# A change to a kernel

A Trainium2 kernel in Tile. Each change is traced through the code before it is run; then its result is given, and at the end why.

## The inputs

From the reference program:

~~~python
D_MODEL = 1024
BATCH = 1
SEQ = 256
DEPTH = 1
DEC_BATCH = 8
DEC_SEQ = 8
PAST_LEN = 2048
PAGE_SIZE = 128
D_FF = 2816
D_INNER = 2 * D_MODEL
M_HEADDIM = 64
M_HEADS = D_INNER // M_HEADDIM
M_GROUPS = 4
M_HPG = M_HEADS // M_GROUPS
D_STATE = 128
D_CONV = 4
CONV_DIM = D_INNER + 2 * M_GROUPS * D_STATE
SSD_CHUNK = 128
HEAD_DIM = 64
Q_HEADS = D_MODEL // HEAD_DIM
KV_HEADS = 4
Q_PER_KV = Q_HEADS // KV_HEADS
D_ATTN = Q_HEADS * HEAD_DIM
CMP_BLOCK = 32
CMP_HIDDEN = 2 * HEAD_DIM
SEL_BLOCK = 64
SEL_TOPK = 16
WINDOW = 512
Q_BLOCK = 16
NUM_BUCKETS = 32
MAX_DISTANCE = 2048
EPS = 1e-6
PROJ_SIZES = (D_INNER, CONV_DIM, M_HEADS, D_ATTN, 6 * KV_HEADS * HEAD_DIM, 3 * Q_HEADS, 2 * D_MODEL)
D_PROJ = sum(PROJ_SIZES)
kernel_name = 'hybrid_ssd_nsa_macaron_step'
~~~

The reference program's inputs, by name, type and shape:

~~~text
x_prompt: float32 [1, 256, 1024]
x_sample: float32 [8, 8, 1024]
cache_kv: float32 [1, 160, 128, 4, 4, 64]
cache_win: float32 [1, 8, 512, 2, 4, 64]
state_ssm: float32 [1, 8, 32, 64, 128]
state_conv: float32 [1, 8, 3, 3072]
page_table: int32 [8, 16]
rel_bias: float32 [32, 16]
ffn1_norm: float32 [1, 1024]
ffn1_w_in: float32 [1, 1024, 5632]
ffn1_w_out: float32 [1, 2816, 1024]
mix_norm: float32 [1, 1024]
w_in_proj: float32 [1, 1024, 9808]
conv_w: float32 [1, 4, 3072]
conv_b: float32 [1, 3072]
dt_bias: float32 [1, 32]
a_log: float32 [1, 32]
d_skip: float32 [1, 32]
ssm_norm: float32 [1, 2048]
qk_norm: float32 [1, 4, 64]
cmp_pe: float32 [1, 2, 32, 64]
cmp_w1: float32 [1, 2, 32, 64, 128]
cmp_w2: float32 [1, 2, 128, 64]
w_branch_ssm: float32 [1, 2048, 1024]
w_branch_attn: float32 [1, 1024, 1024]
w_out: float32 [1, 1024, 1024]
ffn2_norm: float32 [1, 1024]
ffn2_w_in: float32 [1, 1024, 5632]
ffn2_w_out: float32 [1, 2816, 1024]
~~~

## The kernel

This version passes the check below. Parts that the changes do not touch are left out, as marked.

~~~python
from contextlib import ExitStack
import numpy as np
import concourse.bass as bass
import concourse.tile as tile
from concourse import mybir
from concourse.bass import ds
from concourse._compat import with_exitstack
F32 = mybir.dt.float32
F32R = mybir.dt.float32r
BF16 = mybir.dt.bfloat16
I32 = mybir.dt.int32
AF = mybir.ActivationFunctionType
ALU = mybir.AluOpType
AX = mybir.AxisListType
PSUM = bass.MemoryType.PSUM
DRAM = bass.MemoryType.DRAM
D = 1024
LP = 256
NB = 8
T = 8
NT = LP + NB * T
FF = 2816
KF = FF // 128
PAST = 2048
NPG = 16
EPS = 1e-6
BIG = 2.0 ** 100
TINY = 1.17549435e-38
NBK = 32
MAXD = 2048
TL = 2120
DC = 2055
P_N1, P_NM, P_N2, P_CW, P_CB, P_SN, P_DS, P_QN, P_DTB, P_AL, P_PE, P_W2, P_QR = (
    0, 8, 16, 24, 120, 144, 160, 176, 180, 181, 182, 214, 342)
P_END = 406
_C = {}
# ... lines 37 to 41 left out
C_KEEP = _C["flip"][0]
C_END = _off
def _qh(h2, hp, g):
    return (h2 + 2 * hp) * 4 + g
def constants():
    c = np.zeros((128, C_END), np.float32)
    def put(name, a):
        o, w = _C[name]
        c[: a.shape[0], o : o + w] = a.reshape(a.shape[0], w)
# ... lines 51 to 87 left out
    return c, oh, np.tile(um, (128, 1))
PROJ_Q, PROJ_X, PROJ_Z, PROJ_M = 0, 21, 45, 61
MG = 12
XBC_RUN = [i for q in range(4) for i in (4 * q, 4 * q + 1, 4 * q + 2, 4 * q + 3, 16 + q, 20 + q)]
PROJ_RUN = [12] + list(range(12)) + [17, 18, 19, 20, 13, 14, 15, 16] + [PROJ_X + i for i in XBC_RUN] + [PROJ_M + i for i in range(MG)] + [PROJ_Z + i for i in range(16)] + [PROJ_M + i for i in range(MG, 16)]
POOL = (0, 1, 0, 1, 0, 1, 0, 1)
CG = 2
RATE = (0.56, 1.0, 1.0, 1.0, 1.1, 1.1, 1.0)
IDLE = "idle"
class Sched:
    def __init__(self):
        self.q, self.credit, self.rate, self.later = [], 0.0, 1.0, []
    def add(self, *gens):
        self.q += gens
    def defer(self, n, f):
        self.later.append([n, f])
    def flush(self):
        while self.later:
            self.later.pop(0)[1]()
    def step(self):
        for _ in range(len(self.q)):
            s = self.q.pop(0)
            r = next(s, StopIteration)
            if r is not StopIteration:
                self.q.append(s)
                if r is not IDLE:
                    return
    def tick(self):
        for x in self.later:
            x[0] -= 1
        while self.later and self.later[0][0] <= 0:
            self.later.pop(0)[1]()
        self.credit += self.rate
        while self.credit >= 1.0:
            self.credit -= 1.0
            self.step()
        if not self.q:
            self.credit = 0.0
    def drain(self):
        while self.q:
            self.step()
def chain(*gens):
    for x in gens:
        yield from x
# ... lines 132 to 144 left out
def wait(n):
    for _ in range(n):
        yield
@with_exitstack
def step_kernel(ctx, tc, I, O):
# ... lines 150 to 152 left out
    S = Sched()
    cp = ctx.enter_context(tc.tile_pool(name="cp", bufs=1))
    hp_ = ctx.enter_context(tc.tile_pool(name="hp", bufs=1))
    wp = ctx.enter_context(tc.tile_pool(name="wp", bufs=2))
    tp = ctx.enter_context(tc.tile_pool(name="tp", bufs=2))
    ps = ctx.enter_context(tc.tile_pool(name="ps", bufs=2, space=PSUM))
    dp = ctx.enter_context(tc.tile_pool(name="dp", bufs=1, space=DRAM))
    def bank(tag, shape=(128, 512)):
        bufs = dict(pd=3, sc=2, pt=2, po=1)[tag]
        t = ps.tile([128, 512], F32, tag=tag, bufs=bufs, name=f"ps_{tag}")[: shape[0], : int(np.prod(shape[1:]))]
        if len(shape) == 3:
            t = t.rearrange("p (a b) -> p a b", a=shape[1])
        elif len(shape) == 4:
            t = t.rearrange("p (a b c) -> p a b c", a=shape[1], b=shape[2])
        return t
    par = cp.tile([128, P_END], F32, name="par")
    con = cp.tile([128, C_KEEP], F32, name="con")
    pt = cp.tile([1, 128], I32, name="pt")
    ones = cp.tile([128, 128], F32, name="ones")
    g.memset(ones, 1.0)
    def C(name, rows=slice(0, 128)):
        o, w = _C[name]
        return con[rows, o : o + w]
    ident = C("id")
    trev = dp.tile([16, TL], F32, name="trev")
    ascr = dp.tile([2, 32, NT], F32, name="ascr")
    xsp = dp.tile([128, 8, NT], F32, name="xsp")
    def gcopy(out, src):
        g.tensor_scalar(out, src, 1.0, 0.0, op0=ALU.mult, op1=ALU.add)
    def flat(t):
        return t.rearrange("p a b -> p (a b)")
    def rsqrt(out, src, scale, shape, pool, tag, tmp=None):
        if tmp is None:
            x = pool.tile(shape, F32, tag=tag + "x", name=tag + "x", bufs=1)
            t = pool.tile(shape, F32, tag=tag + "t", name=tag + "t", bufs=1)
# ... lines 188 to 192 left out
        for _ in range(3):
            v.tensor_tensor(t, out, out, op=ALU.mult)
            v.scalar_tensor_tensor(t, t, -0.5, x, op0=ALU.mult, op1=ALU.mult)
            v.scalar_tensor_tensor(out, t, 1.5, out, op0=ALU.add, op1=ALU.mult)
    def split(hi, lo, src, eh="a"):
        if eh == "a":
            a.copy(hi, src)
        else:
            gcopy(hi, src)
        v.tensor_tensor(lo, src, hi, op=ALU.subtract)
    def twice(out, src, idn):
        for r in range(2):
            pe.matmul(out[64 * r : 64 * r + 64], src, idn, start=True, stop=True)
    blocks = []
    def add_blocks(ap, kt):
        out = []
        for k in range(0, kt, 8):
            n = min(8, kt - k)
            out.append((len(blocks), n))
            blocks.append((ap[:, 128 * k : 128 * (k + n)], n))
        return out
# ... lines 214 to 224 left out
    NRAW, SA = 2, 2
    def w_load():
        i = st["load"]
        if i < len(blocks):
            ap, n = blocks[i]
            r = wp.tile([128, 1024], F32, tag="raw", bufs=NRAW, name="wraw")
            sp.dma_start(r[:, : n * 128], ap)
            st["raw"][i] = r
            st["load"] += 1
    def w_hi():
        i = st["split"]
        if i < len(blocks):
            n = blocks[i][1] * 128
            h = wp.tile([128, 1024], F32R, tag="wh", bufs=SA + 1, name="wh")
            a.copy(h[:, :n], st["raw"][i][:, :n])
            st["hl"][i] = [h, None]
            st["split"] += 1
    def w_lo():
        i = st["split"] - 1
        if i in st["raw"]:
            n = blocks[i][1] * 128
            l = wp.tile([128, 1024], F32R, tag="wl", bufs=SA + 1, name="wl")
            v.tensor_tensor(l[:, :n], st["raw"].pop(i)[:, :n], st["hl"][i][0][:, :n], op=ALU.subtract)
            st["hl"][i][1] = l
            w_load()
    def w_ready(i):
        while st["split"] <= min(i, len(blocks) - 1):
            w_hi()
            w_lo()
    def dense(unit, xh, xl, out, cut=2):
        k0, K = 0, sum(n for _, n in unit)
        for i, n in unit:
# ... lines 257 to 270 left out
    class Squares:
        def __init__(self, n, delay=0):
            self.n, self.i, self.delay = n, 0, delay
        def square(self, x):
            if self.i == 0:
                self.acc = self.last = tp.tile([128, NT], F32, tag="sqa", bufs=1, name="sqa")
            else:
                self.last = tp.tile([128, NT], F32, tag="sq", name="sq")
            a.activation(self.last, x, AF.Square)
            self.i += 1
        def gather(self, e):
            if 1 < self.i < self.n:
                e.tensor_tensor(self.acc, self.acc, self.last, op=ALU.add)
        def add(self, x):
            self.square(x)
            self.gather(g)
            if self.i == self.n:
                S.defer(self.delay, self.sums)
        def add_all(self, x, t):
            for h in range(2):
                a.activation(t[:, 4 * h : 4 * h + 4, :], x[:, 4 * h : 4 * h + 4, :], AF.Square)
            for n in (4, 2):
                g.tensor_tensor(t[:, 0:n, :], t[:, 0:n, :], t[:, n : 2 * n, :], op=ALU.add)
            self.acc, self.last = t[:, 0, :], t[:, 1, :]
            S.defer(self.delay, self.sums)
        def sums(self):
            self.col = bank("pt", (128, 3))
            for i in range(3):
                n = 128 if i < 2 else 64
                for s in (self.acc, self.last):
                    pe.matmul(self.col[:n, i : i + 1], s[:, 128 * i : 128 * i + n], ones[:, 0:1], start=s is self.acc,
                              stop=s is self.last)
        def roots(self, rs, scale=1.0 / D):
            cs = tp.tile([128, 3], F32, tag="ncol", bufs=1, name="ncol")
            v.memset(cs, 1.0)
            v.tensor_copy(cs[:, 0:2], self.col[:, 0:2])
            v.tensor_copy(cs[:64, 2:3], self.col[:64, 2:3])
            rsqrt(rs, cs, scale, [128, 3], tp, "nr")
    def spread_rows(bc, rs):
        for i in range(3):
            n = 128 if i < 2 else 64
            pe.matmul(bc[:, 128 * i : 128 * i + n], rs[:n, i : i + 1].to_broadcast([n, 128]), ident[:n, :n],
                      start=True, stop=True)
    def norm_pre(x, k, gcol, hh, hl):
        h = tp.tile([128, NT], F32, tag="hf", name="hf")
        v.tensor_scalar(h, x[:, k, :], par[:, gcol + k : gcol + k + 1], None, op0=ALU.mult)
        split(hh[:, k, :], hl[:, k, :], h)
    def norm_scale(sq, pool):
        rsb = pool.tile([128, NT], F32, name="rsb")
        rs = tp.tile([128, 3], F32, tag="nrs", bufs=1, name="nrs")
        def spread():
            bc = bank("pt", (128, NT))
            spread_rows(bc, rs)
            a.copy(rsb, bc)
        S.defer(sq.delay + 1, lambda: sq.roots(rs))
        S.defer(sq.delay + 6, spread)
        return rsb
    def norm_apply(x, sq, gcol, hh, hl, fill=0):
# ... lines 329 to 331 left out
        rs = tp.tile([128, 3], F32, tag="nrs", bufs=1, name="nrs")
# ... lines 333 to 338 left out
        for k in range(9):
            if k < 8:
                h = tp.tile([128, NT], F32, tag="hf", name="hf")
# ... lines 342 to 347 left out
        def __init__(self, t0, n0, t1):
            self.t0, self.n0, self.t1 = t0, n0, t1
        def __getitem__(self, key):
            p, k, f = key
            return self.t0[p, k, f] if k < self.n0 else self.t1[p, k - self.n0, f]
    def ffn(win, wout, hh, hl, rsb, pool, evac):
        ax = hp_.tile([128, 24, NT], F32R, tag="Ax", name="ah")
        ah = ax[:, 0:KF, :]
        al0 = hp_.tile([128, 16, NT], F32R, tag="Az", name="al0")
        al1 = pool.tile([128, KF - 18, NT], F32R, tag="al1", name="al1")
        al = Cat(al0, 16, Cat(al1, KF - 18, ax[:, KF:, :]))
        def gate(s, pg):
            v.tensor_tensor(s, pg, rsb, op=ALU.mult)
            a.activation(s, s, AF.Silu)
        def product(m, s, pu):
            f = tp.tile([128, NT], F32, tag="hf", name="ff")
            v.tensor_tensor(f, s, pu, op=ALU.mult)
            v.tensor_tensor(f, f, rsb, op=ALU.mult)
            split(ah[:, m, :], al[:, m, :], f, "g")
        first = None
        for m in range(KF):
            s = tp.tile([128, NT], F32, tag="sg", name="sg")
# ... lines 370 to 388 left out
    fp = f1.enter_context(tc.tile_pool(name="fp", bufs=1))
    x = fp.tile([128, 8, NT], F32, tag="x", name="x")
# ... lines 391 to 401 left out
    kcv = hp_.tile([128, 8 * NT], F32, tag="OT", name="kcv")
    kT, vc = (kcv[:, 1024 * i : 1024 * i + 1024].rearrange("p (b f) -> p b f", b=NB) for i in range(2))
    kraw = kT.rearrange("p b (a d) -> p b a d", a=2)
    kss = cp.tile([128, NB, 2], F32, name="kss")
    krs = cp.tile([128, NB, 2], F32, name="krs")
    pew = cp.tile([128, 2], F32, name="pew")
    rel = fp.tile([NBK + 1, 16], F32, name="rel")
    held, LAG = [], 1
    raws, parts, w1q, loaded = {}, {}, [None] * 4, []
    free = [fp.tile([128, 2048], F32, name=f"pg{i}") for i in range(4)]
    def take(key, n):
        raws[key] = free.pop(0)
        return raws[key].rearrange("p (n f) -> p n f", n=n)
    def release(*keys):
        for k in keys:
            held.append([LAG, raws.pop(k)])
    def load_w1(c):
        sp.dma_start(take(("w", c), 16), I["w1c"][:, c])
    def page(s, half):
        return raws[s, half].rearrange("p (g f) -> p g f", g=8)
    def w1raw(c):
        return raws["w", c].rearrange("p (j f) -> p j f", j=16)
    def split_w1(c, q):
        t = w1raw(c)[:, 4 * q : 4 * q + 4, :]
        w1q[q] = [fp.tile([128, 4, 128], F32R, tag=f"w1{x}{q}", name=f"w1{x}{q}") for x in "hl"]
        split(*w1q[q], t)
    def load_pages(s, half, i):
        c, b = divmod(s, NB)
        if i == 0:
            take((s, half), 8)
        e = (sp, g)[POOL[i]]
        r = e.value_load(pt[0:1, 16 * b + 8 * half + i : 16 * b + 8 * half + i + 1], min_val=0, max_val=159)
        e.dma_start(page(s, half)[:, i, :], I["cache"][ds(r, 1), :, 256 * c : 256 * c + 256].rearrange("o p f -> p (o f)"))
    def split_hi(s, q):
        h = fp.tile([128, 16, 64], F32R, tag="pgh", bufs=2, name="pgh")
        for half in range(2):
            a.copy(h[:, 8 * half : 8 * half + 8, :], page(s, half)[:, :, 64 * q : 64 * q + 64])
        parts[s, q] = [h]
    def split_lo(s, q):
        l = fp.tile([128, 16, 64], F32R, tag="pgl", bufs=2, name="pgl")
        h = parts[s, q][0]
        for half in range(2):
            v.tensor_tensor(l[:, 8 * half : 8 * half + 8, :], page(s, half)[:, :, 64 * q : 64 * q + 64],
                            h[:, 8 * half : 8 * half + 8, :], op=ALU.subtract)
        parts[s, q].append(l)
        if q == 3:
            release((s, 0), (s, 1))
    NS = 2 * NB
# ... lines 450 to 463 left out
    def positions(c):
        p = bank("po", (128, 1))
        for j in range(16):
            o = P_PE + 16 * c + j
            pe.matmul(p, w1raw(c)[:, j, :], par[:, o : o + 1], start=j == 0, stop=j == 15)
        v.tensor_copy(pew[:, c : c + 1], p)
        release(("w", c))
    def cmp_stream():
        loads = loader()
        def load(n):
            for x_ in held:
                x_[0] -= 1
            while held and held[0][0] < 0:
                free.append(held.pop(0)[1])
            for _ in range(n):
                next(loads, None)
# ... lines 480 to 486 left out
        oht = fp.tile([NBK + 1, TL - 2048], F32, tag="hid", bufs=1, name="oht")
# ... lines 488 to 494 left out
        for k in (0, 320, 640, 960, 1280, 1600, 1920, 2048):
# ... lines 496 to 498 left out
            tv = tp.tile([16, NT], F32, tag="sq", name="tv")
# ... lines 500 to 515 left out
        for s in range(NS):
            c, b = divmod(s, NB)
            ph = bank("sc", (128, 256))
            for q in range(4):
# ... lines 520 to 546 left out
                if q == 3:
                    hid = fp.tile([128, 4, 16, 4], F32, tag="hid", bufs=1, name="hid")
                    a.activation(hid, ph.rearrange("p (g h n) -> p h g n", g=16, h=4), AF.Silu, bias=pew[:, c : c + 1])
                    def second(hid=hid, c=c, b=b):
# ... lines 551 to 558 left out
                        else:
                            v.tensor_copy(flat(kraw[:, b]), pk)
                            t = tp.tile([128, NT], F32, tag="sq", name="ksq")[:, 0:128].rearrange("p (a d) -> p a d", a=2)
# ... lines 562 to 585 left out
    hh = hp_.tile([128, 8, NT], F32R, tag="hh", name="hh")
    hl = hp_.tile([128, 8, NT], F32R, tag="hl", name="hl")
# ... lines 588 to 590 left out
    for k in range(9):
        if k < 8:
            hs.append(tp.tile([128, NT], F32, tag=("hf", "sg")[k % 2], name="hs"))
# ... lines 594 to 604 left out
    S.rate = RATE[0]
    sq = Squares(8)
    def evac1(m, p):
        v.scalar_tensor_tensor(x[:, m, :], p, 0.5, x[:, m, :], op0=ALU.mult, op1=ALU.add)
        sq.add(x[:, m, :])
    ffn(w1in, w1out, hh, hl, rsb, fp, evac1)
    hh = hp_.tile([128, 8, NT], F32R, tag="hh", name="hh")
    hl = hp_.tile([128, 8, NT], F32R, tag="hl", name="hl")
# ... lines 613 to 617 left out
    ap_ = at.enter_context(tc.tile_pool(name="ap", bufs=1))
    qbs = ap_.tile([128, NB, 2, 64], F32, name="qbs")
    gts = ap_.tile([128, 3, NB], F32, name="gts")
    ocs = ap_.tile([128, NB, 64], F32, name="ocs")
    msk = ap_.tile([32, NB, 128], BF16, name="msk")
    otl = ap_.tile([128, NB, 2, 64], F32, name="otl")
    mtl = ap_.tile([128, NB, 2, 2], F32, name="mtl")
    dtv = ap_.tile([128, NT], F32, name="dtv")
    tk = ap_.tile([128, 2, 3, 32], F32, name="tk")
    tks = ap_.tile([128, 4, 32], F32, name="tks")
    er = ap_.tile([128, 32], F32, name="er")
    cdb = ap_.tile([128, 32, 10], F32, name="cdb")
    g.memset(qbs, 0.0)
    idb = ap_.tile([32, 32], BF16, name="idb")
    gcopy(idb, ident[:32, :32])
    cst = ExitStack()
    cvs = cst.enter_context(tc.tile_pool(name="cvs", bufs=1))
    a1 = ExitStack()
    pp = a1.enter_context(tc.tile_pool(name="pp", bufs=1))
    qn = pp.tile([128, 8, NT], F32, name="qn")
    knp = pp.tile([128, 2, 2, 256], F32, name="knp")
    vtp = pp.tile([128, 2, 2, 256], F32, name="vtp")
    pb = pp.tile([128, 8, 256], F32, name="pb")
    gsg = pp.tile([48, NT], F32, name="gsg")
    kTp = pp.tile([128, 2, 8], F32, name="kTp")
    vcp = pp.tile([8, 4, 64], F32, name="vcp")
    gtp = pp.tile([128, 4, 24], F32, name="gtp")
    w1t = hp_.tile([128, 5120], F32, tag="Ax", name="w1t")
# ... lines 646 to 648 left out
    pq = a0.enter_context(tc.tile_pool(name="pq", bufs=1))
    kraw2 = pq.tile([128, 4, NT], F32, name="kraw2")
    vr = pq.tile([128, 4, NT], F32, name="vr")
    def bl(o, m, n):
        return st["blob"][:, o : o + m * n].rearrange("p (a b) -> p a b", a=m)
# ... lines 654 to 656 left out
    def load_bias(dst, k0, n, step=1):
        for t in range(T):
            src = bass.AP(tensor=tr0.tensor, offset=tr0.offset + 7 - t + k0, ap=[[TL, 16], [step, n]])
            sp.dma_start(dst[t :: T, :], src)
    tb = pq.tile([128, 8], F32, name="tb")
    cb = pq.tile([128, 64], F32, name="cb")
    def prompt_bias():
        st["blob"] = hp_.tile([128, 5120], F32, tag="Az", name="blob")
# ... lines 665 to 680 left out
    def qk_norm(ssq):
        rs = pq.tile([24, NT], F32, name="qrs")
        tmp = [tp.tile([128, NT], F32, tag="sg", name="qrx")[:24] for _ in range(2)]
        rsqrt(rs, ssq, 1.0 / 64, [24, NT], pq, "qr", tmp)
        gq = pq.tile([128, 1], F32, name="gq")
        v.tensor_scalar(gq, par[:, P_QN : P_QN + 1], 0.125, None, op0=ALU.mult)
        r2 = pq.tile([56, NT], F32R, tag="vst", name="qr2")
        i2 = pq.tile([56, 24, 64], F32R, name="qi2")
# ... lines 689 to 714 left out
    def gates_rows():
# ... lines 716 to 722 left out
        t = pq.tile([128, 24, 8], F32, tag="gtt", name="gtt")
# ... lines 724 to 734 left out
    R = slice(64, 96)
    def decays():
# ... lines 737 to 758 left out
        ea = pq.tile([128, 1], F32, name="ea")
# ... lines 760 to 768 left out
        for lo, hi in ((0, 128), (128, 256)):
# ... lines 770 to 795 left out
        last = pq.tile([128, 10], F32, name="clast")
# ... lines 797 to 805 left out
    def values_tok():
        for t in range(2):
            pv = bank("pt")
            for i in range(4):
                pe.transpose(pv[:, 128 * i : 128 * i + 128], vr[:, i, 128 * t : 128 * t + 128], ident)
            a.copy(flat(vtp[:, t]), pv)
            yield
    def new_keys():
        vst = pq.tile([128, 256], F32, tag="vst", name="vst")
# ... lines 815 to 828 left out
        s = pq.tile([128, 2, NB, 8], F32, name="ts")
# ... lines 830 to 841 left out
        pT = pq.tile([128, 128], F32, tag="gtt", name="tpT")
# ... lines 843 to 845 left out
        g.tensor_tensor(pm, pT.unsqueeze(1).to_broadcast([128, NB, 128]), C("rm").unsqueeze(2).to_broadcast([128, NB, 128]),
                        op=ALU.mult)
# ... lines 848 to 859 left out
    def prompt_cmp():
        kr = pq.tile([8, 4, 64], F32, name="pkr")
        for c in range(2):
# ... lines 863 to 868 left out
            hid = pq.tile([128, 4, 8], F32, tag="phid", bufs=2, name="phid")
            y = pq.tile([128, 32], F32, tag="sy", name="sy")
            th = pq.tile([128, 32], F32, tag="sth", name="sth")
# ... lines 872 to 881 left out
        ks = tp.tile([128, NT], F32, tag="sq", name="pks")[:8, 0:256].rearrange("p (a d) -> p a d", a=4)
        s = pq.tile([8, 4], F32, name="pss")
        rs = pq.tile([8, 4], F32, name="prs")
# ... lines 885 to 887 left out
        v.tensor_tensor(kr, kr, rs.unsqueeze(2).to_broadcast([8, 4, 64]), op=ALU.mult)
# ... lines 889 to 895 left out
    def cmp_sample():
# ... lines 897 to 905 left out
        m = pq.tile([128, NB], F32, name="cm")
# ... lines 907 to 921 left out
        ic = pq.tile([128, 2, 32, 2], F32, name="ic")
        v.tensor_copy(ic.rearrange("p a b c -> p (a b c)"), im)
        ib = pq.tile([128, 2, 32], F32, name="ib")
        v.tensor_tensor(ib, ic[:, :, :, 0], ic[:, :, :, 1], op=ALU.add)
        yield
        rk = pq.tile([128, 2, 30], F32, name="rk")
        U = [bl(960, 30, 30), bl(1860, 30, 30)]
# ... lines 929 to 934 left out
        cs = pq.tile([128, 2, 30], F32, name="rkc")
# ... lines 936 to 940 left out
        v.tensor_tensor(rk, rk, lim.unsqueeze(1).to_broadcast([128, 2, 30]), op=ALU.is_lt)
# ... lines 942 to 960 left out
        for q in range(2):
            tps = bank("pt")
            for i in range(4):
                pe.transpose(tps[:, 128 * i : 128 * i + 128], px[:, 4 * q + i, :], ident)
            a.copy(flat(pT[q]), tps)
        yield from wait(2)
        for b in range(NB):
# ... lines 968 to 975 left out
    def close(st_):
        st_.close()
        yield
    prs = [cvs.tile([128, 347], F32, name=f"pr{i}") for i in range(2)]
    cwh = cvs.tile([128, 120], F32, name="cwh")
    ncv = cvs.tile([128, 24, 27], F32, name="ncv")
    scv = cvs.tile([128, 24, NB, 3], F32, name="scv")
# ... lines 983 to 986 left out
    def conv_unit(n, i, p):
        pr = prs[n % 2]
        ps_ = pr[:, 259:347].rearrange("p (b k) -> p b k", b=NB)
        gcopy(ps_[:, :, 0:3], scv[:, i])
        a.copy(pr[:, 3:259], p[:, 0:256])
        a.copy(ps_[:, :, 3:11], p[:, 256:320].rearrange("p (b t) -> p b t", b=NB))
        gcopy(ncv[:, i, 0:3], pr[:, 256:259])
        gcopy(ncv[:, i, 3:27].rearrange("p (b k) -> p b k", b=NB), ps_[:, :, 8:11])
        o = cvs.tile([128, 344], F32, tag="cvo", bufs=2, name="cvo")
        th = cvs.tile([128, 344], F32, tag="cvt", bufs=2, name="cvt")
        w = lambda k: cwh[:, 4 * i + k : 4 * i + k + 1]
        g.tensor_scalar(o, pr[:, 0:344], w(0), cwh[:, 96 + i : 97 + i], op0=ALU.mult, op1=ALU.add)
        def taps():
            for k in range(1, 4):
                v.scalar_tensor_tensor(o, pr[:, k : k + 344], w(k), o, op0=ALU.mult, op1=ALU.add)
            a.activation(th, o, AF.Tanh)
        def gate():
            v.scalar_tensor_tensor(xbc[:, i, 0:256], th[:, 0:256], 1.0, o[:, 0:256], op0=ALU.add, op1=ALU.mult)
            oS = o[:, 256:344].rearrange("p (b k) -> p b k", b=NB)
            tS = th[:, 256:344].rearrange("p (b k) -> p b k", b=NB)
            v.scalar_tensor_tensor(xbc[:, i, 256:].rearrange("p (b t) -> p b t", b=NB), tS[:, :, 3:11], 1.0,
                                   oS[:, :, 3:11], op0=ALU.add, op1=ALU.mult)
        S.defer(2, taps)
        S.defer(4, gate)
    def prompt_attn():
        a0.close()
        pr_stack = ExitStack()
        pl = pr_stack.enter_context(tc.tile_pool(name="pr", bufs=1))
# ... lines 1015 to 1017 left out
        pend = {}
        def build(qc):
            for hp in range(2):
                r = slice(64 * hp, 64 * hp + 64)
                g.tensor_scalar(qbp[qc % 2][r, :, 64 * hp : 64 * hp + 64], qn[r, 0:8, 64 * qc : 64 * qc + 64], -1.0, 0.0,
                                op0=ALU.mult, op1=ALU.add)
        def cmp_a(qc):
# ... lines 1025 to 1028 left out
            sc = pl.tile([128, 8, 8], F32, tag="psc", name="psc")
            m = pl.tile([128, 8], F32, tag="psm", name="psm")
            s = sc[:, :, :nb]
            bcast = m.unsqueeze(2).to_broadcast([128, 8, nb])
            v.tensor_tensor(s, pc[:, :, :nb], pb[:, :, k0 + 31 :: 32], op=ALU.add)
            v.tensor_reduce(out=m, in_=s, axis=AX.X, op=ALU.min)
            v.tensor_scalar(m, m, 1e20, None, op0=ALU.min)
            v.tensor_tensor(s, s, bcast, op=ALU.subtract)
            a.activation(s, s, AF.Exp, scale=-1.0)
            v.reduce_sum(m, s, axis=AX.X)
# ... lines 1039 to 1044 left out
        def cmp_b(qc, q):
            nb, sc = 2 * (qc + 1), pend["c"]
            tps = bank("pt")
            for i in range(4):
                pe.transpose(tps[:nb, 128 * i : 128 * i + 128], sc[:, 4 * q + i, :nb], ident)
            a.copy(flat(pcT[qc % 2][:nb, 4 * q : 4 * q + 4]), tps[:nb])
        def scores(i):
            qc, u = divmod(i, 8)
# ... lines 1053 to 1055 left out
            P = pl.tile([128, 2, 256], F32, tag="pS", bufs=3, name="pS")
            m = pl.tile([128, 4], F32, tag="pm", bufs=5, name="pm")
# ... lines 1058 to 1064 left out
        def norm(i):
            qc, u = divmod(i, 8)
            nk = 64 * (qc + 1)
            P, m = pend["s", i]
            v.reciprocal(m[:, 2:4], m[:, 2:4])
            for br in range(2):
                o = 3 * u + 1 + br
                g.tensor_scalar(P[:, br, :nk], P[:, br, :nk], m[:, 2 + br : 3 + br], gtp[:, qc, o : o + 1], op0=ALU.mult,
                                op1=ALU.mult)
        def transposes(i):
            qc = i // 8
            nk = 64 * (qc + 1)
            P = pend.pop(("s", i))[0]
            tps = bank("pt")
            pT = pl.tile([128, 4, 128], F32, tag="pT", bufs=2, name="pT")
# ... lines 1080 to 1084 left out
            for k in range((nk + 127) // 128):
                n = min(128, nk - 128 * k)
                a.copy(flat(pT[:n, 2 * k : 2 * k + 2, :]), tps[:n, 256 * k : 256 * k + 256])
            pend["t", i] = pT
        def values(i):
            qc, u = divmod(i, 8)
            nk, h2, nb = 64 * (qc + 1), u // 4, 2 * (qc + 1)
            nt = (nk + 127) // 128
            pT = pend.pop(("t", i))
            if u == 0:
                pend["po"] = bank("po", (128, 8, 64))
# ... lines 1096 to 1105 left out
            if u == 7:
                a.copy(st["OT"][:, :, 64 * qc : 64 * qc + 64], po)
        build(0)
        yield from wait(2)
# ... lines 1110 to 1144 left out
    def sample_attn():
        sk = ExitStack()
        pl = sk.enter_context(tc.tile_pool(name="sl", bufs=1))
        bias = pl.tile([128, PAST], F32, name="bias")
        load_bias(bias, 0, PAST)
        wb = pl.tile([128, 8], F32, name="wb")
        sp.dma_start(wb, I["wm"])
        v.tensor_tensor(wb, wb, bias[:, 1536:1544], op=ALU.add)
        KV, pend = {}, {}
        NCH = 5 * NB
        ring = [pl.tile([128, 4, 512], F32, name=f"KV{i}") for i in range(5)]
        ring.append(flat(xbc[:, 16:24, :])[:, 0:2048].rearrange("p (t f) -> p t f", t=4))
        KVS = ()
        def load_kv(i):
            if i >= NCH:
                return
            b, u = divmod(i, 5)
            t = KV[i] = ring[i % len(ring)]
            if u == 4:
                sp.dma_start(t, I["cwin"][b].rearrange("p (t f) -> p t f", t=4))
                return
            for j in range(4):
                q = 16 * b + 4 * u + j
# ... lines 1168 to 1170 left out
        def scores(i):
            b, u = divmod(i, 5)
            if u == 0:
                ms = pl.tile([128, 16], F32, tag="ms", bufs=3, name="ms")
# ... lines 1175 to 1180 left out
            if u < 4:
                pe.matmul(p, msk[:, b, :], idb[:, 8 * u : 8 * u + 8].unsqueeze(2).to_broadcast([32, 8, 64]), start=False,
                          stop=True)
            P = pl.tile([128, 512], F32, tag="P", bufs=4, name="P")
# ... lines 1185 to 1194 left out
        def transposes(i):
            P = pend.pop(("s", i))
            tps = bank("pt")
            for j in range(4):
                pe.transpose(tps[:, 128 * j : 128 * j + 128], P[:, 128 * j : 128 * j + 128], ident)
            pT = pl.tile([128, 4, 128], F32, tag="sT", bufs=2, name="sT")
            a.copy(flat(pT), tps)
            pend["t", i] = pT
        def values(i):
            b, u = divmod(i, 5)
            pT, V = pend.pop(("t", i)), KV.pop(i)
            if u == 0:
                pend["o"] = bank("po", (128, 5, 64))
            po = pend["o"]
            for j in range(4):
                for c in range(4):
                    pe.matmul(po[32 * c : 32 * c + 32, u, :], pT[:, j, 32 * c : 32 * c + 32],
                              V[:, j, 256 + 64 * c : 320 + 64 * c], start=j == 0, stop=j == 3)
            load_kv(i + len(ring))
        def combine_copy(b):
            r = pl.tile([128, 8, 64], F32, tag="R", bufs=1, name="R")
            a.copy(r[:, 0:5, :], pend.pop("o"))
            pend["r"] = r
        def combine(b):
            mx, sm = pend.pop(("mx", b))
            r = pend.pop("r")
            a.copy(r[:, 5:7, :], otl[:, b])
            a.copy(r[:, 7, :], ocs[:, b, :])
            v.tensor_copy(mx[:, 5:7], mtl[:, b, :, 0])
            v.tensor_copy(sm[:, 5:7], mtl[:, b, :, 1])
            wt = pl.tile([128, 24], F32, tag="w", bufs=1, name="w")
# ... lines 1226 to 1229 left out
            v.tensor_tensor(q[:, 1:2], mx[:, 4:5], mx[:, 6:7], op=ALU.max)
            v.tensor_scalar(w[:, 0:4], mx[:, 0:4], q[:, 0:1], None, op0=ALU.subtract)
            v.tensor_tensor(w[:, 5:7], mx[:, 5:7], q[:, 0:2], op=ALU.subtract)
            v.tensor_tensor(w[:, 4:5], mx[:, 4:5], q[:, 1:2], op=ALU.subtract)
            a.activation(w[:, 0:7], w[:, 0:7], AF.Exp)
            yield
# ... lines 1236 to 1246 left out
            yield
            v.tensor_tensor(r, r, w.unsqueeze(2).to_broadcast([128, 8, 64]), op=ALU.mult)
            v.reduce_sum(ocs[:, b, :], r.rearrange("p s d -> p d s"), axis=AX.X)
        comb = iter(())
# ... lines 1251 to 1286 left out
    def ssd():
        s3 = ExitStack()
        sx = s3.enter_context(tc.tile_pool(name="sx", bufs=1))
        c0, e0 = ascr[0], ascr[1]
        pend = {}
        items = [(q, c) for q in range(4) for c in range(3)]
        NH, AHEAD = 7, 5
        def info(c):
            return (128, 128 * c, tk[:, c, 0, :], tk[:, c, 1, :], tk[:, c, 2, :], C("trp")) if c < 2 else \
                (64, 256, tks[:, 0, :], tks[:64, 1, :], tks[:, 2, :], C("trs", slice(0, 64)))
        def load_ab(i):
            if i < 12:
                q, c = items[i]
                n, t0 = info(c)[:2]
                ab = sx.tile([128, 8, 128], F32, tag="ab", bufs=4, name="ab")
                src = bass.AP(tensor=c0.tensor, offset=c0.offset + 8 * q * NT + t0, ap=[[0, n], [NT, 8], [1, n]])
                sp.dma_start(ab[:n, :, :n], src)
                pend["ab", i] = ab
        def decay(i):
            if i >= 12:
                return
            q, c = items[i]
            n, t0, dt, cs, te, tri = info(c)
            ab = pend["ab", i]
            for h in range(8):
                a.activation(ab[:n, h, :n], ab[:n, h, :n], AF.Relu, bias=cs[:, 8 * q + h : 8 * q + h + 1], scale=-1.0)
            a.activation(ab[:n, :, :n], ab[:n, :, :n], AF.Exp, scale=-1.0)
        def stage_a(i):
            q, c = items[i]
            n, t0, dt, cs, te, tri = info(c)
            ab = pend["ab", i]
            p = bank("sc", (128, 256))
            pe.matmul(p[:n, :n], xbc[:, 16 + q, t0 : t0 + n], xbc[:, 20 + q, t0 : t0 + n], start=True, stop=True)
            turn = pe.transpose if c < 2 else twice
            turn(p[:, 128:256], xbc[:, 16 + q, t0 : t0 + n], ident)
            cb = sx.tile([128, 128], F32, tag="cbt", bufs=2, name="cbt")
            v.tensor_tensor(cb[:n, :n], p[:n, :n], tri, op=ALU.mult)
            if c < 2:
                bt = sx.tile([128, 128], F32, tag="btok", bufs=2, name="btok")
                a.copy(bt, p[:, 128:256])
            else:
                bs = sx.tile([128, 128], F32R, tag="bs", bufs=1, name="bs")
                a.copy(bs, p[:, 128:256])
                v.tensor_tensor(bs[64:128], p[64:128, 128:256], bs[64:128], op=ALU.subtract)
                bt = sx.tile([128, NB, 128], F32R, tag="bz", bufs=1, name="bz")
                g.tensor_tensor(bt, bs.unsqueeze(1).to_broadcast([128, NB, 128]),
                                C("rm").unsqueeze(2).to_broadcast([128, NB, 128]), op=ALU.mult)
            p = bank("pt")
            for k in range(4):
                turn(p[:, 128 * k : 128 * k + 128], xbc[:, 4 * q + k, t0 : t0 + n], ident)
            xdt = sx.tile([128, 512], F32, tag="xdt", bufs=2, name="xdt")
            xde = sx.tile([128, 512], F32, tag="xde", bufs=2, name="xde")
            d3 = lambda t: t.rearrange("p (h d) -> p h d", d=64)
            bb = lambda t: t[:, 8 * q : 8 * q + 8].unsqueeze(2).to_broadcast([128, 8, 64])
            v.tensor_tensor(d3(xdt), d3(p), bb(dt), op=ALU.mult)
            v.tensor_tensor(d3(xde), d3(xdt), bb(te), op=ALU.mult)
            if c == 2:
                xh = sx.tile([128, 512], F32R, tag="xh", bufs=1, name="xh")
                xl = sx.tile([64, 512], F32R, tag="xl", bufs=1, name="xl")
                a.copy(xh, xde)
                v.tensor_tensor(xl, xde[:64], xh[:64], op=ALU.subtract)
                xde = xh, xl
            pend["x", i] = xdt, xde, bt
            pend["xdt", i] = xdt
            pend["cb", i] = cb
        def weigh(i):
            if i >= 12:
                return
            n, cb, ab = info(items[i][1])[0], pend.pop(("cb", i)), pend["ab", i]
            v.tensor_tensor(ab[:n, :, :n], ab[:n, :, :n], cb[:n, :n].unsqueeze(1).to_broadcast([n, 8, n]), op=ALU.mult)
        def stage_b(i):
            q, c = items[i]
            n, t0 = info(c)[:2]
            ab, xdt = pend.pop(("ab", i)), pend["xdt", i]
            py = bank("pt", (128, 4, 128))
            for k in range(4):
                for xx in range(2):
                    h = 2 * k + xx
                    pe.matmul(py[64 * xx : 64 * xx + 64, k, :n], xdt[:n, 64 * h : 64 * h + 64], ab[:n, h, :n],
                              start=True, stop=True)
            off = None
            if c == 1:
# ... lines 1369 to 1372 left out
                off = sx.tile([128, 4, 128], F32, tag="ys", bufs=1, name="off")
                v.tensor_tensor(off, pf, pend.pop("ecb"), op=ALU.mult)
            elif c == 2:
                off = pend.pop("yoff")
            for k in range(4):
                j = 4 * q + k
# ... lines 1379 to 1383 left out
        def state(i):
            q, c = items[i]
            xdt, xde, bt = pend.pop(("x", i))
            p = bank("sc")
            pe.matmul(p, bt, xde, start=True, stop=True)
            if c == 0:
                St = sx.tile([128, 512], F32, tag="St", bufs=2, name="St")
                a.copy(St, p)
                pend["S"] = St
            else:
                St = pend.pop("S")
                s3_ = St.rearrange("p (h d) -> p h d", d=64)
                v.tensor_tensor(s3_, s3_, cdb[:, 8 * q : 8 * q + 8, 1:2].to_broadcast([128, 8, 64]), op=ALU.mult)
                v.tensor_tensor(St, St, p, op=ALU.add)
                pend["out"] = O["ssmP"][:, 512 * q : 512 * q + 512], St
        def load_h(j):
            if j < 32:
                q, b = divmod(j, 8)
                t = sx.tile([128, 512], F32, tag="h0", bufs=NH, name="h0")
                sp.dma_start(t, I["ssm"][b, :, 512 * q : 512 * q + 512])
                pend["h", j] = t
        def load_ecb(q):
            ecb = sx.tile([128, 4, 128], F32, tag="ecb", bufs=1, name="ecb")
            for xx in range(2):
                src = bass.AP(tensor=e0.tensor, offset=e0.offset + (8 * q + xx) * NT + 128,
                              ap=[[0, 64], [2 * NT, 4], [1, 128]])
                sp.dma_start(ecb[64 * xx : 64 * xx + 64], src)
            pend["ecb"] = ecb
        def fill_cz(q):
            for half in range(2):
                gcopy(cz[:, 4 * half : 4 * half + 4, 8 * half : 8 * half + 8],
                      xbc[:, 20 + q, 256 + 32 * half : 288 + 32 * half].rearrange("p (b t) -> p b t", t=T))
        def store():
            if "out" in pend:
                sp.dma_start(*pend.pop("out"))
        def carried(q, i):
            xdt, xde, bt = pend.pop(("x", i))
            py = bank("po")
            for b in range(NB):
                j = 8 * q + b
                if b % CG == 0:
                    for x_ in range(CG):
                        r = 32 * ((b + x_) % 4)
                        pe.matmul(py[r : r + 32, :], cz[:, b + x_, :], pend["h", j + x_], start=b + x_ < 4, stop=b + x_ >= 4)
                h0 = pend.pop(("h", j))
                h3 = h0.rearrange("p (h d) -> p h d", d=64)
                g.tensor_tensor(h3, h3, cdb[:, 8 * q : 8 * q + 8, 2 + b : 3 + b].to_broadcast([128, 8, 64]), op=ALU.mult)
                p = bank("sc")
                pe.matmul(p, bt[:, b, :], xde[0], start=True, stop=False)
                pe.matmul(p, bt[:64, b, :], xde[1], start=False, stop=True)
                v.tensor_tensor(h0, h0, p, op=ALU.add)
                store()
# ... lines 1436 to 1439 left out
            ys = sx.tile([128, 512], F32, tag="ys", bufs=1, name="ys")
            v.tensor_tensor(ys.rearrange("p (h d) -> p h d", d=64), py.rearrange("p (h d) -> p h d", d=64),
                            er[:, 8 * q : 8 * q + 8].unsqueeze(2).to_broadcast([128, 8, 64]), op=ALU.mult)
            yield from wait(2)
            p = bank("pt")
            for k in range(4):
                pe.transpose(p[:, 128 * k : 128 * k + 128], ys[:, 128 * k : 128 * k + 128], ident)
            yoff = sx.tile([128, 4, 64], F32, tag="yoff", bufs=1, name="yoff")
            p5 = p.rearrange("p (k r x) -> p k r x", k=4, r=4)
            for half in range(2):
                a.copy(yoff[:, :, 32 * half : 32 * half + 32].rearrange("p k (r t) -> p k r t", r=4),
                       p5[:, :, :, 8 * half : 8 * half + 8])
            pend["yoff"] = yoff
            yield
        cz = sx.tile([128, NB, 32], F32, name="cz")
        g.memset(cz, 0.0)
        for i in range(2):
            load_ab(i)
        for j in range(AHEAD):
            load_h(j)
        load_ecb(0)
        yield from wait(2)
        decay(0)
        stage_a(0)
        yield
        weigh(0)
        for i in range(12):
            q, c = items[i]
            load_ab(i + 2)
            decay(i + 1)
# ... lines 1470 to 1481 left out
            if c < 2:
                state(i)
                yield
            store()
        ready["ssd"] = True
        s3.close()
    def attention():
        st["OT"] = hp_.tile([128, 8, NT], F32, tag="OT", name="OT")
        yield from chain(pace(3), prompt_attn(), pace(4), ssd(), pace(5), sample_attn())
    ready = {("c", 0): False, ("c", 1): False, "w1t": False, "side": False}
    ready.update(qk=False, gates=False, v=False, conv=False, prompt=False, nk=False, ssd=False)
    def until(name):
        while not ready[name]:
            yield IDLE
    ssq = bank("po", (24, NT))
    def pace(i):
        S.rate = RATE[i]
        yield IDLE
    def done(name):
        ready[name] = True
        yield IDLE
    early = chain(cmp_keys(), prompt_bias(), until("gates"), both(gates_rows(), decays()))
    prep = both(cmp_sample(), chain(until("v"), new_keys()))
    S.rate = RATE[1]
# ... lines 1506 to 1513 left out
    for i in range(12):
        p = bank("pd", (128, NT))
        dense(wproj[i], hh, hl, p)
        s = tp.tile([128, NT], F32, tag="sq", name="sq")
        a.activation(s, p, AF.Square)
        a.copy(qn[:, i, :] if i < 8 else kraw2[:, i - 8, :], p)
        o = _C["sq"][0] + 22 - 2 * i
        S.defer(3, lambda i=i, o=o, s=s: pe.matmul(ssq, con[:, o : o + 24], s, start=i == 0, stop=i == 11))
    for i in range(4):
        p = bank("pd", (128, NT))
# ... lines 1524 to 1528 left out
        kv = tp.tile([128, NT], F32, tag="hf", name="kvf")
        a.copy(kv, p)
        sp.dma_start(O["kvT"][:, 8 + i, :], kv)
        for hp in range(2):
# ... lines 1533 to 1536 left out
    for i in range(4):
        p = bank("pd", (128, NT))
        dense(wproj[13 + i], hh, hl, p)
        a.copy(vr[:, i, :], p)
    sp.dma_start(O["kvT"][:, 4:8, :], vr)
    ready["v"] = True
    def force(cond):
        while not cond():
            S.step()
    force(lambda: ready["w1t"])
    xbc = hp_.tile([128, 24, NT], F32, tag="Ax", name="xbc")
    for n, i in enumerate(XBC_RUN):
# ... lines 1549 to 1555 left out
    ready["conv"] = True
    force(lambda: ready["prompt"])
    mg = hp_.tile([128, 16, NT], F32, tag="Az", name="mg")
    def merge_gates(lo, hi):
        for i in range(lo, hi):
            p = bank("pd", (128, NT))
            dense(wproj[PROJ_M + i], hh, hl, p)
            a.activation(mg[:, i, :], p, AF.Tanh, scale=0.5)
    merge_gates(0, MG)
    force(lambda: ready["ssd"])
    def group_norm(q, sq):
        rs = tp.tile([128, 3], F32, tag="grs", bufs=1, name="grs")
        def apply():
            bc = bank("pt", (128, NT))
            spread_rows(bc, rs)
            for k in range(4 * q, 4 * q + 4):
                s = xbc[:, k, :]
                v.scalar_tensor_tensor(s, s, par[:, P_SN + k : P_SN + k + 1], bc, op0=ALU.mult, op1=ALU.mult)
        S.defer(5, lambda: sq.roots(rs, 1.0 / 512))
        S.defer(10, apply)
    def z_unit(i, p, sq):
        th = tp.tile([128, NT], F32, tag="sg", name="zth")
        y = xbc[:, i, :]
        a.activation(th, p, AF.Tanh, scale=0.5)
        def gated():
            v.scalar_tensor_tensor(th, th, 1.0, p, op0=ALU.add, op1=ALU.mult)
            v.scalar_tensor_tensor(y, y, 0.5, th, op0=ALU.mult, op1=ALU.mult)
        S.defer(1, gated)
        S.defer(2, lambda: sq.square(y))
        S.defer(3, lambda: sq.gather(v))
        if i % 4 == 3:
            S.defer(4, sq.sums)
            group_norm(i // 4, sq)
    for i in range(16):
# ... lines 1590 to 1598 left out
    so = ctx.enter_context(tc.tile_pool(name="so", bufs=1))
    x2 = so.tile([128, 8, NT], F32, name="x2")
    sp.dma_start(x2, xsp)
    OT = st["OT"]
    oh_ = so.tile([128, 8, NT], F32R, name="oh_")
    ol_ = so.tile([128, 8, NT], F32R, name="ol_")
    for k in range(8):
        split(oh_[:, k, :], ol_[:, k, :], OT[:, k, :])
    yh = so.tile([128, 16, NT], F32R, tag="yh", name="yh")
    yl = Cat(hp_.tile([128, 8, NT], F32R, tag="hh", name="yl0"), 8, hp_.tile([128, 8, NT], F32R, tag="hl", name="yl1"))
    def y_split():
        for k in range(16):
            split(yh[:, k, :], yl[:, k, :], xbc[:, k, :], "g" if k % 2 else "a")
            if k % 2:
                yield
    S.rate = RATE[6]
# ... lines 1615 to 1621 left out
    mhl = hp_.tile([128, 16, NT], F32R, tag="Ax", name="mhl")
# ... lines 1623 to 1631 left out
    hx = so.tile([128, 16, NT], F32R, tag="yh", name="hx")
# ... lines 1633 to 1640 left out
    def evac2(m, p):
        v.scalar_tensor_tensor(x2[:, m, :], p, 0.5, x2[:, m, :], op0=ALU.mult, op1=ALU.add)
        sp.dma_start(O["yT"][:, m, :], x2[:, m, :])
    ffn(w2in, w2out, hh, hl, rsb, so, evac2)
def _tiled(w, cols=None):
    if cols is not None:
        w = w[:, cols]
    k, m = w.shape
    return np.ascontiguousarray(w.reshape(k // 128, 128, m // 128, 128).transpose(2, 1, 0, 3).reshape(m // 128, 128, k))
def _ffn_cols():
    out = []
    for m in range(KF):
        out += list(range(128 * m, 128 * m + 128)) + list(range(FF + 128 * m, FF + 128 * m + 128))
    return np.array(out)
KV_ORDER = (2, 4, 3, 5, 0, 1)
def _proj_cols():
# ... lines 1657 to 1659 left out
    def q_tile(h2, g):
        return np.concatenate([q0 + _qh(h2, hp, g) * 64 + d for hp in range(2)])
    def kv_tile(c, h2):
        return np.concatenate([kv0 + c * 256 + (h2 + 2 * hp) * 64 + d for hp in range(2)])
    for h2 in range(2):
        for g in range(4):
# ... lines 1666 to 1676 left out
    for base, n in ((x0, 24), (z0, 16), (m0, 16)):
        for i in range(n):
            cols.append(base + 128 * i + np.arange(128))
    return np.concatenate(cols)
def _layout(inp):
    f = {k: np.asarray(a) for k, a in inp.items()}
    A = {}
    xx = np.concatenate([f["x_prompt"][0], f["x_sample"].reshape(64, D)], 0)
# ... lines 1685 to 1725 left out
    par[:, P_QN : P_QN + 4] = np.tile(f["qk_norm"][0].T, (2, 1))
# ... lines 1727 to 1733 left out
    t = np.tile(np.arange(8), 16)
    A["wm"] = np.where(np.arange(8)[None, :] < t[:, None], -BIG, 0.0).astype(np.float32)
    return {k: np.ascontiguousarray(a) for k, a in A.items()}
_OUT = {"yT": (128, 8, NT), "kvT": (128, 12, NT), "winT": (NB, 128, 2048), "convT": (128, 24, 27),
        "ssmP": (128, 2048), "ssmS": (NB, 128, 2048)}
def _unlayout(r):
# ... lines 1740 to 1754 left out
    c = np.ascontiguousarray
    return (c(y[:LP][None]), c(y[LP:].reshape(NB, T, D)), c(paged[:LP][None, None]), c(win[:LP][None, None]),
            c(r["ssmP"].T.reshape(1, 1, 32, 64, 128)), c(cv[:3].reshape(1, 1, 3, 3072)),
            c(paged[LP:].reshape(1, NB, T, 4, 4, 64)), c(nw[None]),
            c(r["ssmS"].transpose(0, 2, 1).reshape(1, NB, 32, 64, 128)), c(cv[3:].reshape(1, NB, 3, 3072)))
def kernel(**inputs):
    import concourse.bacc as bacc
    from concourse.bass_utils import run_bass_kernel_spmd
    nc = bacc.Bacc("TRN2", target_bir_lowering=False, num_devices=1)
    arrays = {f"in_{k}": x for k, x in _layout(inputs).items()}
    I = {k[3:]: nc.dram_tensor(k, x.shape, mybir.dt.from_np(x.dtype), kind="ExternalInput").ap() for k, x in arrays.items()}
    O = {k: nc.dram_tensor(f"out_{k}", s, F32, kind="ExternalOutput").ap() for k, s in _OUT.items()}
    with tile.TileContext(nc) as tc:
        step_kernel(tc, I, O)
    r = run_bass_kernel_spmd(nc, [arrays], core_ids=[0])
    return _unlayout({k: np.asarray(r.results[0][f"out_{k}"]) for k in _OUT})
~~~

## The check

Each version is built for the chip and then run in the instruction-level simulator with its race detector on. The run must end, and the outputs must be finite and agree with the reference within bounds. A version can fail by a data race, a semaphore race, a deadlock, NaN or inf, wrong values, a read of memory that it has not written, or a refusal by the build. The simulator fills memory that was never written with NaN and refuses most reads of bytes that still belong to an earlier tile. Tile gives a tile its slot at its first write; tiles of one tag take their slots in the order in which the code first writes them, while other ready work may be reordered; a deadlock over slots is found when the kernel is built. The race detector takes semaphore waits and drains, with what follows from them, as order. Queue order serves between TensorE's matmuls and transposes, except in the row-tile case below; on another engine it does not order a compute instruction's write after an earlier compute instruction's read, whatever the distance. It also counts as data races, when nothing orders them, two engines on one PSUM bank and 32-partition quadrant, reads included; two matmuls from different row tiles of one tiling mode into one bank and quadrant; and two Pool instructions in which different Q7 cores both read or both write the same 16 partitions, the cores being counted from each operand's start partition. A wait on an engine's compute instruction covers its earlier compute instructions. Most reads of SBUF or PSUM bytes last written under another tensor's name are refused, padding included.

## Change 1, to the kernel above

~~~diff
--- before.py
+++ after.py
@@ -1326,11 +1326,10 @@
                 a.copy(bt, p[:, 128:256])
             else:
                 bs = sx.tile([128, 128], F32R, tag="bs", bufs=1, name="bs")
+                bt = sx.tile([128, 128], F32, tag="btok", bufs=2, name="btok")
                 a.copy(bs, p[:, 128:256])
-                v.tensor_tensor(bs[64:128], p[64:128, 128:256], bs[64:128], op=ALU.subtract)
-                bt = sx.tile([128, NB, 128], F32R, tag="bz", bufs=1, name="bz")
-                g.tensor_tensor(bt, bs.unsqueeze(1).to_broadcast([128, NB, 128]),
-                                C("rm").unsqueeze(2).to_broadcast([128, NB, 128]), op=ALU.mult)
+                v.tensor_copy(bt[64:128], p[64:128, 128:256])
+                bt = bs, bt
             p = bank("pt")
             for k in range(4):
                 turn(p[:, 128 * k : 128 * k + 128], xbc[:, 4 * q + k, t0 : t0 + n], ident)
@@ -1340,15 +1339,22 @@
             bb = lambda t: t[:, 8 * q : 8 * q + 8].unsqueeze(2).to_broadcast([128, 8, 64])
             v.tensor_tensor(d3(xdt), d3(p), bb(dt), op=ALU.mult)
             v.tensor_tensor(d3(xde), d3(xdt), bb(te), op=ALU.mult)
-            if c == 2:
-                xh = sx.tile([128, 512], F32R, tag="xh", bufs=1, name="xh")
-                xl = sx.tile([64, 512], F32R, tag="xl", bufs=1, name="xl")
-                a.copy(xh, xde)
-                v.tensor_tensor(xl, xde[:64], xh[:64], op=ALU.subtract)
-                xde = xh, xl
             pend["x", i] = xdt, xde, bt
             pend["xdt", i] = xdt
             pend["cb", i] = cb
+        def parts(i):
+            if i >= 12 or items[i][1] < 2:
+                return
+            xdt, xde, (bs, bt) = pend["x", i]
+            xh = sx.tile([128, 512], F32R, tag="xh", bufs=1, name="xh")
+            xl = sx.tile([64, 512], F32R, tag="xl", bufs=1, name="xl")
+            a.copy(xh, xde)
+            v.tensor_tensor(bs[64:128], bt[64:128], bs[64:128], op=ALU.subtract)
+            bz = sx.tile([128, NB, 128], F32R, tag="bz", bufs=1, name="bz")
+            g.tensor_tensor(bz, bs.unsqueeze(1).to_broadcast([128, NB, 128]),
+                            C("rm").unsqueeze(2).to_broadcast([128, NB, 128]), op=ALU.mult)
+            pend["x", i] = xdt, (xh, xl), bz
+            S.defer(1, lambda: v.tensor_tensor(xl, xde[:64], xh[:64], op=ALU.subtract))
         def weigh(i):
             if i >= 12:
                 return
@@ -1453,7 +1459,7 @@
             yield
         cz = sx.tile([128, NB, 32], F32, name="cz")
         g.memset(cz, 0.0)
-        for i in range(2):
+        for i in range(3):
             load_ab(i)
         for j in range(AHEAD):
             load_h(j)
@@ -1462,11 +1468,11 @@
         decay(0)
         stage_a(0)
         yield
+        decay(1)
         weigh(0)
         for i in range(12):
             q, c = items[i]
-            load_ab(i + 2)
-            decay(i + 1)
+            load_ab(i + 3)
             if i + 1 < 12:
                 stage_a(i + 1)
             yield
@@ -1481,6 +1487,9 @@
             yield
             if c < 2:
                 state(i)
+            parts(i + 1)
+            decay(i + 2)
+            if c < 2:
                 yield
             store()
         ready["ssd"] = True
~~~

### Trace

1. Hunks in order.
 - Hunk 1: for c == 2, `stage_a` now takes an F32 `btok` tile. It copies PSUM rows 64:128 into that tile instead of subtracting there and then. `bz` leaves this place, and `bt` becomes the pair `bs, bt`.
 - Hunk 2: `xh`/`xl` leave `stage_a`. A new `parts(i)` does the splits of `bs` and `xde`, builds `bz`, and hands the `xl` subtraction to `S.defer(1, ...)`.
 - Hunk 3: three `ab` tiles are loaded before the loop instead of two.
 - Hunk 4: `decay(1)` moves before the loop. The loop loads `i + 3`.
 - Hunk 5: `parts(i + 1)` and `decay(i + 2)` come after `state(i)`, with the `yield` for c < 2 behind them.

2. Are the bytes of the new `btok` tile written before they are read? `v.tensor_copy(bt[64:128], p[64:128, 128:256])` writes partitions 64 to 127, all 128 columns. The only reader for c == 2 is `v.tensor_tensor(bs[64:128], bt[64:128], bs[64:128], op=ALU.subtract)`, over the same range. Rows 0 to 63 stay unwritten and are not read. Rows 64 to 127 of `p` come from `twice`, whose r = 1 matmul writes `out[64:128]`. The range is covered.

3. Is the arithmetic the same? Before, rows 64:128 of `bs` became p minus the rounded p. Now `bt` holds p in F32 and the same subtraction runs later, output F32R. `bz` takes `bs` after it, as before. The operands are legal: two SBUF inputs of one VectorE instruction, both starting at partition 64, hence one quadrant. The Trainium skill (VectorE page) ties the two-instruction hang to inputs that start in different quadrants, which is not the case here. The PSUM copy is a single PSUM input with an SBUF output, also legal. The ScalarE copy and the VectorE copy both read one `sc` bank; Tile serializes two engines on one bank within a tensor.

4. Slots of `btok`, bufs = 2. First writes now go 0, 1, 2, 3 and so on.
 - `stage_a(2)` in trip 1 needs the slot of item 0, whose last reader is `state(0)` in trip 0.
 - `stage_a(3)` in trip 2 needs item 1's slot, read by `state(1)` in trip 1.
 - `stage_a(4)` in trip 3 needs item 2's slot, read by `parts(2)` in trip 1.
 - `stage_a(11)` in trip 10 needs item 9's slot, read by `state(9)` in trip 9.
 Each release precedes the demand in emission, so no cycle appears. The tile has the same size and tag, so no space is added.

5. Slots of `bs`, `bz`, `xh`, `xl`, bufs = 1. For q = 1 (item 5), `bs` is written by `stage_a(5)` in trip 4. Item 2's `bs` was last read by the `bz` multiply in trip 1. `parts(5)` runs in trip 4. `bz`, `xh` and `xl` of item 2 are read by `carried`, which pops `pend["x", i]`. The call to `carried` is left out; its use of item i's triple and `stage_b`'s pop of `yoff` place it in trip 2, ahead of trip 4. These tags close.

6. Does `parts` find its entry in the right form? In trip 1, `stage_a(2)` sets `pend["x", 2] = xdt, xde, (bs, bt)`, and `parts(2)` unpacks exactly that. In trip 0, `parts(1)` returns because `items[1][1]` is 1. In trip 2, `parts(3)` returns because c is 0. In trip 10, `parts(11)` works; in trip 11, `parts(12)` returns on `i >= 12`. `carried` then sees `xdt, (xh, xl), bz`, the shape it uses as `xde[0]`, `xde[1]`, `bt[:, b, :]`.

7. `ab`, bufs = 4. Before the loop items 0, 1, 2 are loaded, and trip 0 loads 3: four tiles, four slots. Trip 1 loads 4 into item 0's slot; its last reader is `stage_b(0)`, whose call is in the left-out lines, by its name in trip 0. Trip 8 loads 11, trip 9 asks for 12 and returns. Is each decay after its load? `decay(1)` follows the preloads. Trip 0 runs `decay(2)` on the tile preloaded as item 2, with n = 64, matching `ab[:n, :, :n]`. Trip 1 runs `decay(3)`, loaded in trip 0. Trip 9 runs `decay(11)`, loaded in trip 8; trip 10's `decay(12)` returns. `weigh(0)` follows `decay(0)`. The later `weigh` calls are left out, but `decay(i + 1)` is now emitted a trip earlier than before, so none can precede it.

8. `xde`, bufs = 2. Item 2's `xde` is read by `a.copy(xh, xde)` and by the deferred subtraction. `stage_a(3)` takes the other slot, released by `state(1)`. `stage_a(4)` in trip 3 reuses item 2's slot, well after trip 1's deferral if that fires in time.

9. Does the deferred `xl` write come before `pe.matmul(p, bt[:64, b, :], xde[1], start=False, stop=True)`? `parts(2)` runs in one step. Two printed yields separate it from `carried`: the `if c < 2: yield`, then the one after `stage_a(3)`. So `carried` runs at least two steps later. `tick` first fires due entries, then spends credit. With rate 1.1 and leftover below 1, one tick makes at most two steps. Hence the second following step belongs to a later tick, and that tick fires n = 1 before stepping. Under ticks the write comes first.

10. Can the head of `later` hold it back? The loop only tests `later[0][0]`. Apart from the one in `parts`, no printed line defers anything during `merge_gates`; the conv entries have delays 2 and 4, and are likely spent before `parts(2)`. So no longer entry stands ahead on the printed path.

11. What of `force(lambda: ready["ssd"])`? It calls `S.step()` without `tick`, so a deferral made inside it would not fire. Were `parts(11)`, or the two steps before `carried(3, 11)`, to fall inside that force, `xl` would be read unwritten. After `parts(11)` there remain at least two steps, eight trips over b, two waits, a transpose and `stage_b(11)`. The force must therefore cover the whole last tail for this to bite. The ticks of `dense` are left out, so the count cannot be formed. `merge_gates(0, MG)` supplies twelve dense units with `RATE[4]` = 1.1, and no yield of the ssd was added or removed. Correction to step 9: it closes under ticks only; this residue stays open.

12. Later effects. `parts` emits its ScalarE copy, VectorE subtraction and Pool multiply where Tile sees every tile by name, and the semaphores follow. The Pool multiply starts at partition 0 on all operands, so each core keeps its own 16 partitions. The earlier `decay` changes only when ScalarE works in place on `ab`; `weigh` and `stage_b` depend on it through the tile.

13. Weighing. Slots, shapes, quadrants and values close. The riskiest access is the matmul that reads deferred `xl`; `self.later.pop(0)[1]()` ahead of the credit loop in `tick` closes it while `dense` ticks. Only a long `force` tail could break it, as a read of unwritten memory. The forecast is a pass, with that possibility next.

Verdict before the run: it passes the check (chance of passing: 73 in 100).

### Result

The version read memory that it had not written, or went out of bounds.

~~~text
RuntimeError: Attempt to read data for sbuf tensor xl_11190 (id: 1019) accessed memory that's potentially conflicting with
  - xl_10848 (line 1350, id: 980)
~~~

## Trying a fix

Step 11 found this: inside `force`, `S.step()` runs without `tick`. Tile `xl_11190` (id 1019) is read before its deferred write, over bytes of the earlier `xl_10848` (id 980, allocated at line 1350). The `S.defer(1, ...)` line is at fault; the subtraction must be emitted within `parts`.

~~~diff
--- before.py
+++ after.py
@@ -1355,5 +1355,5 @@
                             C("rm").unsqueeze(2).to_broadcast([128, NB, 128]), op=ALU.mult)
             pend["x", i] = xdt, (xh, xl), bz
-            S.defer(1, lambda: v.tensor_tensor(xl, xde[:64], xh[:64], op=ALU.subtract))
+            v.tensor_tensor(xl, xde[:64], xh[:64], op=ALU.subtract)
         def weigh(i):
             if i >= 12:
~~~

The write of `xl` now precedes every `carried` matmul in program order, whether `tick` or `force` advances the generator. It also ends the late read of `xde`. No tile is added, and both operands start at partition 0. The single slot of `xl` was last read by the previous group's `carried`. The left-out calls of `weigh` and `stage_b` remain a small risk, since the fault may have hidden a second one behind the moved `decay`. Chance of passing: 91 in 100.

The patched version passed the check.

The run confirms that emitting the subtraction inside `parts` cures the fault in the simulator; the patched version was not run on a chip. It gives up the one-tick delay of this VectorE instruction and keeps the rest of the change. That the read fell inside `force` is likely but not shown, since the ticks in `dense` and the call of `carried` are left out; the message shows only that the read came before the write. "precedes every `carried` matmul" is too wide: it precedes those of its own item, while earlier groups' matmuls come before it.

## Why change 1 failed

The rule comes from the code: a deferred write is ordered by ticks, its reader by generator steps. Deferred entries are fired by `tick` and by `flush`, and `S.step()` fires none. Before the change the subtraction stood in `stage_a`, in the generator's own order, so it preceded `carried` whichever loop advanced the generator.

A chip would be harmed: the matmul would add a product with whatever the slot held, likely the previous group's residual (not run).

The trace in hindsight. Steps 11 and 13 went wrong in the weighing. Step 11 found the mechanism, and step 13 then set it aside as a remote exception, relying on `self.later.pop(0)[1]()` "while `dense` ticks". It took it, without a count, that twelve merge units would bring the ssd past its last deferred write; those ticks cannot be counted from the printed lines.

The printed `force(lambda: ready["ssd"])` stands there for the case where the ssd is not finished, and from then on no tick comes before the generator ends. The contrast with the old place of the subtraction in `stage_a` was visible and was not weighed. The patched version restores that independence from ticks and passed.

Step 11 also weighed only item 11, though a force that began earlier would meet the same unfired write at item 5 or 8. Step 9's recount holds under ticks: credit below 1 plus 1.1 gives at most two steps. The slot counts of steps 4, 5 and 7 hold.

To carry over. When a write moves from a generator's body into a deferred callback, check every driver that can advance its reader: a loop that steps without ticking, such as `force`, can reach the read with the write still queued.
